# A change to a kernel

A Trainium2 kernel in Tile. Each change is traced through the code before it is run; then its result is given, and at the end why.

## The inputs

From the reference program:

~~~python
D_MODEL = 1024
BATCH = 1
SEQ = 256
DEPTH = 2
HEAD_DIM = 64
ROPE_THETA = 10000.0
NORM_EPS = 1e-6
D_FF = 4 * D_MODEL
Q_BLOCK = 128
A_HEADS = D_MODEL // (2 * HEAD_DIM)
IDX_HEADS = 4
DSA_TOPK = 256
B_HEADS = D_MODEL // (2 * HEAD_DIM)
B_KV_GROUPS = 2
CMP_BLOCK = 32
CMP_STRIDE = 16
CMP_HIDDEN = 256
SLC_BLOCK = 64
SLC_TOPN = 16
WINDOW = 512
C_HEADS = D_MODEL // (2 * HEAD_DIM)
EVEN_SPLITS = (A_HEADS * HEAD_DIM, HEAD_DIM, HEAD_DIM, IDX_HEADS * HEAD_DIM, HEAD_DIM, IDX_HEADS, B_HEADS * HEAD_DIM, 6 * B_KV_GROUPS * HEAD_DIM, 3 * B_HEADS)
EVEN_IN = sum(EVEN_SPLITS)
EVEN_MIX = (A_HEADS + B_HEADS) * HEAD_DIM
ODD_MIX = C_HEADS * 2 * HEAD_DIM
ODD_IN = 3 * ODD_MIX
N_MIXERS = 2
N_POOL_LAYERS = (DEPTH + 1) // 2
N_MOBA_LAYERS = DEPTH // 2
POOL_WINDOWS = (2, 4, 8, 16)
N_POOL_GROUPS = len(POOL_WINDOWS)
POOL_GROUP = D_MODEL // N_POOL_GROUPS
N_HEADS = D_MODEL // HEAD_DIM
MOBA_BLOCK = 256
MOBA_TOPK = 3
Q_CHUNK = 128
NUM_BUCKETS = 32
EPS = 1e-6
def setup_inputs(seed=0):
    out = dict(first_inputs(seed))
    for name, value in second_inputs(seed + 1).items():
        if name != "x":
            out[name + "_2"] = value
    return out
def setup_inputs(seed=0):
    import zlib
    import numpy as np
    out = dict(_drawn_inputs(seed))
    spreads = {}
    factors = {'even_cmp_pe': 8.0,
     'odd_lambda': 8.0,
     'norm_mix_2': 8.0,
     'norm_mlp_2': 4.654,
     'pool_scale_2': 4.25,
     'norm_final_2': 7.892,
     'rel_bias_2': 4.937}
    for name, (base, spread) in spreads.items():
        noise = np.random.default_rng([zlib.crc32(name.encode()), seed]).standard_normal(out[name].shape)
        drawn = base * np.exp(spread * noise) if base else spread * noise
        out[name] = jnp.asarray(drawn.astype(out[name].dtype))
    for name, factor in factors.items():
        out[name] = (out[name] * factor).astype(out[name].dtype)
    return out
~~~

## The kernel

This version passes the check below. Parts that the changes do not touch are left out, as marked.

~~~python
import math
from collections import deque
from contextlib import ExitStack
import concourse.bass as bass
import concourse.tile as tile
from concourse import mybir
from concourse._compat import with_exitstack
F32 = mybir.dt.float32
F32R = mybir.dt.float32r
BF16 = mybir.dt.bfloat16
I32 = mybir.dt.int32
AF = mybir.ActivationFunctionType
ALU = mybir.AluOpType
AX = mybir.AxisListType
D = 1024
T = 256
NK = 8
EPS = 1e-6
NEG = -1e30
LAMBDA_INIT = 0.8 - 0.6 * math.exp(-0.3)
C0_W = 476
K_ID, K_C, K_S, K_CM, K_M2, K_DG, K_BM = 0, 128, 256, 384, 414, 798, 926
K_END = 934
V_MIX0, V_MIX1, V_MLP0, V_MLP1, V_FIN, V_MIX0B, V_MIX1B, V_MLP0B, V_MLP1B, V_PS, V_FINB = range(11)
PIECE, PIECE_ATT, RAW_RING, WP_RING = 1024, 512, 4, 3
AHEAD = 2
SUMS_AT, ROWS_AT, HID_AT, HOOK_AT = 8, 4, 10, 8
F_TOPK = 2.4
F_NSA, F_DSA = (0.45, 0.45), (0.7, 0.7)
F_DIFF0, F_DIFF1 = (0.7, 0.7), (0.6, 0.6)
F_MOBA0, F_MOBA1 = (0.8, 0.8), (0.6, 0.6)
class Background:
    def __init__(self):
        self.q = []
    def add(self, gen, front=False):
        e = [gen, 0.0]
        self.q.insert(0 if front else len(self.q), e)
        return e
    def elapse(self, us):
        for e in self.q:
            e[1] -= us
    def step(self):
        e = next((e for e in self.q if e[1] <= 0), None)
        if e is None:
            e = min(self.q, key=lambda e: e[1])
            self.elapse(e[1])
        e[1] = 0.0
        try:
            v = next(e[0])
        except StopIteration:
            self.q = [o for o in self.q if o is not e]
            return 0.0
        if v < 0:
            e[1] = -v
            return 0.0
        self.elapse(v)
        e[1] = 0.0
        return v
    def fill(self, us):
        while us > 0 and self.q:
            us -= self.step()
    def finish(self, e=None):
        while self.q if e is None else any(o is e for o in self.q):
            self.step()
@with_exitstack
def two_blocks_kernel(ctx: ExitStack, tc: tile.TileContext, A, out):
    nc = tc.nc
    ctx.enter_context(tc.manual_schedule())
    pool = lambda name, bufs, **k: ctx.enter_context(tc.tile_pool(name=name, bufs=bufs, **k))
    const = pool("const", 1)
    big = pool("big", 1)
    rawp = pool("rawp", RAW_RING)
    wp = pool("wp", WP_RING)
    gp = pool("gp", 2)
    work = pool("work", 15)
    small = pool("small", 4)
    PS = bass.MemoryType.PSUM
    acc_p = pool("acc_p", 4, space=PS)
    mm_p = pool("mm_p", 2, space=PS)
    tp_p = pool("tp_p", 1, space=PS)
    pv_p = pool("pv_p", 1, space=PS)
    dram = pool("dram", 1, space=bass.MemoryType.DRAM)
    V, S, G, PE = nc.vector, nc.scalar, nc.gpsimd, nc.tensor
    bg = Background()
    fill = bg.fill
    def act(o, i, func=AF.Copy, **k):
        S.activation(o, i, func, **k)
    def tt(o, a, b, op, eng=None):
        (eng or V).tensor_tensor(o, a, b, op=op)
    def stt(o, a, s, b, op0, op1, **k):
        V.scalar_tensor_tensor(o, a, s, b, op0=op0, op1=op1, **k)
    def ts(o, a, s0, s1, op0, op1=None):
        if op1 is None:
            V.tensor_scalar(o, a, s0, None, op0=op0)
        else:
            V.tensor_scalar(o, a, s0, s1, op0=op0, op1=op1)
    def w2k(dt=F32, n=512, name="w2k"):
        return work.tile([128, n], dt, tag="w2k", name=name)
    def sm(n, tag, bufs=4):
        return small.tile([128, n], F32, tag=tag, bufs=bufs, name=tag)
    def att(n, name, dt=F32):
        return big.tile([128, n], dt, tag=name, name=name)
    def mm(ps, a, b, start, stop):
        PE.matmul(ps, a, b, start=start, stop=stop, skip_group_check=True)
    def mm3(ps, a, b, first, last):
        mm(ps, a[0], b[0], first, False)
        mm(ps, a[0], b[1], False, False)
        mm(ps, a[1], b[0], False, last)
    x = big.tile([128, NK, T], F32, name="x")
    xh = big.tile([128, NK, T + 2], F32R, name="xh")
    xl = big.tile([128, NK, T + 2], F32R, name="xl")
    vecs = const.tile([128, 11, 8], F32, name="vecs")
    kc = const.tile([128, K_END], F32, name="kc")
# ... lines 114 to 117 left out
    ones = const.tile([128, 128], F32, name="ones")
    ident16 = const.tile([128, 128], BF16, name="ident16")
    diag16 = const.tile([128, 128], BF16, name="diag16")
    pet = const.tile([128, 2, 16], F32, name="pet")
    w2t = const.tile([128, 2, 2, 64], F32, name="w2t")
    subg = const.tile([128, 1], F32, name="subg")
    bmod = const.tile([128, 96], F32, name="bmod")
    ccol = const.tile([128, 8], F32, name="ccol")
    cact = const.tile([128, D], F32, name="cact")
    mod = const.tile([128, 96], F32, name="mod")
    items = []
    def want(key, ap, n=2048):
        items.append((key, ap, n))
    for c, n in ((0, C0_W), (1, 512), (3, 256), (None, 0), (2, 512), (4, 512)):
        if c is None:
# ... lines 133 to 139 left out
    def want_mlp(name, up, down, o):
        for s in range(16 + AHEAD):
            if s < 16:
                want((name, "u", s), up[o + s])
            if s >= AHEAD:
                want((name, "d", s - AHEAD), down[o + s - AHEAD])
# ... lines 146 to 164 left out
    class Weights:
        def __init__(self):
            self.raw, self.hl = {}, {}
            self.cur = -1
            self.i = self.o = 0
            self.lows = deque()
            self.size = PIECE
        def load(self, i):
            if i < len(items):
                _, ap, n = items[i]
                self.raw[i] = rawp.tile([128, 2048], F32, tag="raw", name="raw")
                nc.sync.dma_start(self.raw[i][:, :n], ap)
        def high(self):
# ... lines 178 to 183 left out
            if o == 0:
                self.hl[i] = (wp.tile([128, 2048], F32R, tag="whi", name="whi"),
                              wp.tile([128, 2048], F32R, tag="wlo", name="wlo"))
            act(self.hl[i][0][:, o:e], self.raw[i][:, o:e])
            self.lows.append((i, o, e))
            self.i, self.o = (i + 1, 0) if e == n else (i, e)
        def low(self):
            i, o, e = self.lows.popleft()
            hi, lo = self.hl[i]
            tt(lo[:, o:e], self.raw[i][:, o:e], hi[:, o:e].bitcast(F32), ALU.subtract)
            if e == items[i][2]:
                del self.raw[i]
                self.load(i + RAW_RING)
        def piece(self):
            self.high()
            if len(self.lows) > 1:
                self.low()
        def progress(self, frac):
            t = self.cur + WP_RING - 1
            while self.i < len(items) and (self.i < t or (self.i == t and self.o < frac * items[t][2])):
                self.piece()
            if frac == 1.0:
                while self.lows:
                    self.low()
        def get(self, *key):
            self.cur += 1
            assert items[self.cur][0] == key, (items[self.cur][0], key)
            while self.i <= self.cur:
                self.high()
            while self.lows and self.lows[0][0] <= self.cur:
                self.low()
            self.hl.pop(self.cur - 1, None)
            if self.raw.pop(self.cur - 1, None) is not None:
                self.load(self.cur - 1 + RAW_RING)
            n = items[self.cur][2]
            if key[0] == "w1":
                return self.raw[self.cur]
            return [t[:, :n] for t in self.hl[self.cur]]
    W = Weights()
    class Modulation:
        def __init__(self):
            self.t, self.n = {}, 0
        def load(self, i):
            if i < 96:
                self.t[i] = gp.tile([128, D], F32, tag="graw", name="graw")
                nc.sync.dma_start(self.t[i], A["w_mod"][i])
        def start(self):
            self.load(0)
            self.load(1)
            t = sm(8, "silu", 1)
            act(t, ccol, AF.Exp, scale=-1.0)
            yield -1.0
            ts(t, t, 1.0, None, ALU.add)
            V.reciprocal(t, t)
            tt(t, t, ccol, ALU.mult)
            for h in range(2):
                dg = diag(t[:, 4 * h:4 * h + 4], 4)
                yield -1.5
                rw = as_rows(dg)
                yield 0.9
                act(cact[:, h * 512:(h + 1) * 512], rw)
        def step(self):
            i = self.n
            if i < 96:
                self.n += 1
                raw = self.t.pop(i)
                stt(raw, raw, 1.0, cact, ALU.mult, ALU.mult, accum_out=mod[:, i:i + 1])
                self.load(i + 2)
    M = Modulation()
    def scaled_split(k, g):
        scaled_high(k, g)
        scaled_low(k, g)
    def scaled_high(k, g):
        act(xh[:, k, :T], x[:, k, :], AF.Copy, scale=g)
    def scaled_low(k, g):
        stt(xl[:, k, :T], x[:, k, :], g, xh[:, k, :T].bitcast(F32), ALU.mult, ALU.subtract)
    def rsqrt(ss, n, scale):
        v = sm(8, "rs_v")[:, :n]
        ts(v, ss, scale, EPS, ALU.mult, ALU.add)
        return rsqrt_of(v, n)
    def rsqrt_of(v, n):
        t = sm(8, "rs_t")[:, :n]
        y = sm(8, "rs_y")[:, :n]
        ts(t.bitcast(I32), v.bitcast(I32), 1, None, ALU.logical_shift_right)
        ts(y.bitcast(I32), t.bitcast(I32), -1.0, float(0x5f3759df), ALU.mult, ALU.add)
        ts(v, v, -0.5, None, ALU.mult)
        for _ in range(3):
            tt(t, y, y, ALU.mult)
            tt(t, t, v, ALU.mult)
            stt(y, t, 1.5, y, ALU.add, ALU.mult)
        return y
    def diag(r, n):
        dg = w2k(name="dg")[:, :n * 128]
        tt(dg.rearrange("p (a t) -> p a t", a=n), ident[:, None, :].to_broadcast([128, n, 128]),
           r[:, :, None].to_broadcast([128, n, 128]), ALU.mult)
        return dg
    def ps_tile(p, name):
        return p.tile([128, 512], F32, tag={acc_p: "acc", mm_p: "mm", tp_p: "tp", pv_p: "pv"}[p], name=name)
    def as_rows(dg, p=tp_p):
        n = dg.shape[1]
        ps = ps_tile(p, "rw")
        mm(ps[:, :n], ones, dg, True, True)
        return ps[:, :n]
    def pair(j):
        return x[:, 2 * j:2 * j + 2, :].rearrange("p a t -> p (a t)")
    class Stats:
        def __init__(self, w=None, p=tp_p):
            self.ps, self.w, self.sq, self.p = None, w, {}, p
            self.m = 1 if w is None else w.shape[2]
        def square(self, j):
            self.sq[j] = w2k(name="sq")
            act(self.sq[j], pair(j), AF.Square)
            if j in (1, 2) and self.w is None:
                tt(self.sq[0], self.sq[0], self.sq.pop(j), ALU.add, G)
        def sum(self, j):
            if j not in self.sq:
                return
            sq = self.sq.pop(j)
            if self.ps is None:
                self.ps = ps_tile(self.p, "ss")
            m = self.m
            for i in range(2):
                wk = ones[:, 0:1] if self.w is None else self.w[:, 2 * j + i, :]
                for b in range(2):
                    mm(self.ps[:, b * m:(b + 1) * m], sq[:, i * T + b * 128:i * T + (b + 1) * 128], wk,
                       j == 0 and i == 0 and b == 0, j == 3 and i == 1)
        def sums(self):
            for j in range(4):
                self.sum(j)
        def cols(self):
            return self.ps[:, :2 * self.m]
        def rstd(self, name):
            y = small.tile([128, 2], F32, tag=name, bufs=1, name=name)
            V.tensor_copy(y, rsqrt(self.cols(), 2, 1.0 / D))
            return y
    def run(gen, at=None):
        n = 0
        while True:
            try:
                next(gen)
            except StopIteration as e:
                return e.value
            n += 1
            if at and n in at:
                at[n]()
    def g_tok(key, w):
        ps = [acc_p.tile([128, 512], F32, tag="acc", name="pj") for _ in range(2)]
        for it in range(2):
            hi, lo = (t.rearrange("p (k n) -> p k n", k=4) for t in W.get(*key, it))
            for kk in range(4):
                k = 4 * it + kk
                for b in range(2):
                    sl = slice(b * 128, (b + 1) * 128)
                    mm3(ps[b][:, :w], (xh[:, k, sl], xl[:, k, sl]), (hi[:, kk, :], lo[:, kk, :]),
                        k == 0, k == NK - 1)
                    W.progress((2 * kk + b + 1) / 8)
                    yield 0.65 * w / 512
        return ps
# ... lines 342 to 358 left out
    class Gather:
        def __init__(self, n):
            self.n, self.i = n, 0
            self.ps = None
        def gen(self, key, parts):
            hi, lo = (t.rearrange("p (k m n) -> p k m n", k=2, m=8) for t in W.get(*key))
            if self.ps is None:
                self.ps = [acc_p.tile([128, 512], F32, tag="acc", name="dn") for _ in range(4)]
# ... lines 367 to 375 left out
    def shifted(ps, rb, scale, o):
        t = w2k(name="sc")
        bias = sm(2, "bias")
        for m in range(2):
            sl = slice(m * T, (m + 1) * T)
            tt(t[:, sl], ps[m][:, :T], rb, ALU.mult)
            ts(bias[:, m:m + 1], ps[m][:, T:T + 1], scale or 1.0, None, ALU.mult)
        for m in range(2):
            sl = slice(m * T, (m + 1) * T)
            act(o[:, sl], t[:, sl], AF.Identity if scale else AF.Relu, bias=bias[:, m:m + 1], scale=scale or 1.0)
    def mlp(name, st, shift, hook=lambda s, part: None):
        g = Gather(16)
        parts, R = {}, {}
        W.size = PIECE
        def sums():
            st.sums()
            R["dg"] = diag(rsqrt(st.cols(), 2, 1.0 / D), 2)
        def rows():
            rb = R["rb"] = att(T, "rb")
            V.tensor_copy(rb, as_rows(R["dg"], acc_p))
            hidden(0)
        def hidden(s):
            ps = P.pop(s)
            r = w2k(name="r")
            if shift:
                shifted(ps, R["rb"], None, r)
            else:
                stt(r.rearrange("p (a t) -> p a t", a=2), ps.rearrange("p (a t) -> p a t", a=2), 0.0, b2(R["rb"]),
                    ALU.max, ALU.mult)
            hh = w2k(F32R, name="hh")
            act(hh, r, AF.Square)
            act(r, r, AF.Square)
            parts[s] = (hh, r)
        def lower(s):
            hh, r = parts[s]
            hl = w2k(F32R, name="hl")
            tt(hl, r, hh.bitcast(F32), ALU.subtract)
            parts[s] = [(hh[:, i * T:(i + 1) * T], hl[:, i * T:(i + 1) * T]) for i in range(2)]
        P = {}
# ... lines 415 to 431 left out
        W.size = PIECE_ATT
        return g
    def b2(r):
        return r[:, None, :].to_broadcast([128, 2, T])
    def rope(ps, c0, nh, Ct, St, o):
        v = ps[:, c0:c0 + nh * 64].rearrange("p (h d) -> p h d", d=64)
        t1 = w2k(name="t1")[:, :nh * 64].rearrange("p (h d) -> p h d", d=64)
        t2 = w2k(name="t2")[:, :nh * 64].rearrange("p (h d) -> p h d", d=64)
        tt(t1, v, Ct[:, None, :].to_broadcast([128, nh, 64]), ALU.mult)
        tt(t2[:, :, 0:32], v[:, :, 32:64], St[:, None, 0:32].to_broadcast([128, nh, 32]), ALU.mult)
        tt(t2[:, :, 32:64], v[:, :, 0:32], St[:, None, 32:64].to_broadcast([128, nh, 32]), ALU.mult)
        tt(o.rearrange("p (h d) -> p h d", d=64), t1, t2, ALU.add, G)
    def transposes(srcs, dst):
        for i in range(0, len(srcs), 2):
            n = min(2, len(srcs) - i)
            ps = tp_p.tile([128, 512], F32, tag="tp", name="tps")
            for j in range(n):
                for b in range(2):
                    PE.transpose(ps[:, j * T + b * 128:j * T + (b + 1) * 128], srcs[i + j][b], ident)
            act(dst[:, i * T:(i + n) * T], ps[:, :n * T])
    def scale_p(p, r):
        ts(p[:, 0:256], p[:, 0:256], r[:, 1:2], None, ALU.mult)
        ts(p[:, 256:384], p[:, 256:384], r[:, 0:1], None, ALU.mult)
    class Unit:
        def __init__(self, q, k, biases=None, tb=None, norm=None, fin=None, vec_evac=False):
            self.q, self.k, self.biases, self.tb, self.norm, self.fin = q, k, biases, tb, norm, fin
            self.vec_evac = vec_evac
        def scores(self):
            ps = mm_p.tile([128, 512], F32, tag="mm", name="sc")
            msk = self.biases is not None
            mm(ps[:, 0:256], self.q[:, 128:256], self.k, True, not msk)
            mm(ps[:, 256:384], self.q[:, 0:128], self.k[:, 0:128], False, not msk)
            if msk:
                (b1, c1), b0 = self.biases
                mm(ps[:, c1:256], ident16, b1, False, True)
                mm(ps[:, 256:384], ident16, b0, False, True)
            self.ps = ps
        def top(self):
            ps = self.ps
            nm = self.nm = sm(2, "nm")
            if self.tb is None:
                src = ps
                V.tensor_reduce(nm[:, 1:2], ps[:, 0:256], AX.X, ALU.max, negate=True)
                V.tensor_reduce(nm[:, 0:1], ps[:, 256:384], AX.X, ALU.max, negate=True)
            else:
                src = w2k(name="lg")
# ... lines 478 to 484 left out
        def exp(self):
            src, nm = self.src, self.nm
            self.p = w2k(name="p")
            self.l = sm(2, "l")
            act(self.p[:, 0:256], src[:, 0:256], AF.Exp, bias=nm[:, 1:2], accum_out=self.l[:, 1:2])
            act(self.p[:, 256:384], src[:, 256:384], AF.Exp, bias=nm[:, 0:1], accum_out=self.l[:, 0:1])
        def normalise(self):
            r = sm(2, "r")
            V.reciprocal(r, self.l)
            if self.norm is None:
                scale_p(self.p, r)
            else:
                self.p = self.norm(self.p, r)
        def transpose(self):
            self.tps = None
            if self.p is not None:
                p = self.p
                ps = self.tps = tp_p.tile([128, 512], F32, tag="tp", name="pT")
                PE.transpose(ps[:, 0:128], p[:, 256:384], ident)
                PE.transpose(ps[:, 128:256], p[:, 0:128], ident)
                PE.transpose(ps[:, 256:384], p[:, 128:256], ident)
        def evac(self):
            if self.tps is not None:
                self.pT = w2k(name="pTs")
                if self.vec_evac:
                    V.tensor_copy(self.pT[:, 0:384], self.tps[:, 0:384])
                else:
                    act(self.pT[:, 0:384], self.tps[:, 0:384])
    post = deque()
    def attend(units, f1, f2):
        n = len(units)
        for i in range(n + 3):
            if i < n:
                units[i].scores()
                bg.elapse(0.75)
            fill(f1)
            if 2 <= i < n + 2:
                units[i - 2].transpose()
                bg.elapse(0.35)
            if i < n:
                units[i].top()
            if 2 <= i < n + 2:
                units[i - 2].evac()
            if i < n:
                units[i].exp()
            if 1 <= i <= n:
                units[i - 1].normalise()
            if post:
                post.popleft()()
            if i >= 3 and units[i - 3].fin:
                units[i - 3].fin(units[i - 3])
                bg.elapse(0.7)
            fill(f2)
        while post:
            post.popleft()()
            fill(f1 + f2)
    def pv_pair(ps, pTs, vs, first, last):
        for i in range(2):
            mm(ps[64 * i:64 * i + 64, 0:T], vs[i][0], pTs[i][:, 0:256], first, False)
        for i in range(2):
            mm(ps[64 * i:64 * i + 64, 128:256], vs[i][1], pTs[i][:, 256:384], False, last)
    def o_split(ps, oh, ol):
        act(oh, ps)
        tt(ol, ps, oh.bitcast(F32), ALU.subtract)
        return oh, ol
    def o_tiles():
        return [big.tile([128, 4, T], F32R, tag=t, name=t) for t in ("opA", "opB")]
    half_rows = [slice(64 * g, 64 * g + 64) for g in range(2)]
    causal = ((diag16, 128), diag16)
    dup = lambda t, c: t[:, None, c:c + 64].to_broadcast([128, 2, 64])
    def tok_tabs(r):
        tabs = small.tile([128, 4, 2, 64], F32, tag="tabs", bufs=1, name="tabs")
        for b in range(2):
            for i, (t, f) in enumerate(((ropeC, 1.0), (ropeS, 1.0), (ropeC, 0.125), (ropeS, 0.125))):
                ts(tabs[:, i, b, :], t[:, b, :], r[:, b:b + 1], f, ALU.mult, ALU.mult)
        return tabs
    def rope8(ps, tabs, t0):
        ro = []
        for b in range(2):
            o = w2k(name="ro")
            rope(ps[b], 0, 8, tabs[:, t0, b, :], tabs[:, t0 + 1, b, :], o)
            ro.append(o)
        return lambda n0, n1: [[ro[b][:, 128 * i:128 * i + 128] for b in range(2)] for i in range(n0, n1)]
    G.memset(ones, 1.0)
# ... lines 569 to 571 left out
    W.raw[0] = rawp.tile([128, 2048], F32, tag="raw", name="raw")
# ... lines 573 to 586 left out
    W.size = C0_W
# ... lines 588 to 593 left out
    W.size = PIECE
# ... lines 595 to 597 left out
    opA, opB = o_tiles()
    l0 = att(1152, "z")
    ka, ki, ks, kw = (l0[:, 256 * i:256 * i + 256] for i in range(4))
    va = l0[:, 1024:1152].rearrange("p (b d) -> p b d", b=2)
    wi = small.tile([128, 2, 4], F32, tag="wi", bufs=1, name="wi")
    gate = small.tile([128, 2, 24], F32, tag="gate", bufs=1, name="gate")
    gv = gate.rearrange("p b (h c) -> p b h c", c=3)
    qi = att(512, "dq1")
    qb = att(1024, "dq0")
    qa = att(1024, "dk0")
    vsw = att(512, "dv0").rearrange("p (b d) -> p b d", b=2)
    L = {}
    def g_turned(ps, t0, dst, flag):
        t = rope8(ps, L["tabs"], t0)
        yield -5.0
        for i in range(2):
            transposes(t(2 * i, 2 * i + 2), dst[i])
            yield 0.44
        L[flag] = True
    halves_of = lambda t: (t[:, 0:512], t[:, 512:1024])
    def g_main():
        ps = yield from g_tok(("c", 1), 512)
        bg.add(g_turned(ps, 0, (qi, l0[:, 512:1024]), "qi"), True)
        ps = yield from g_tok(("c", 3), 256)
        for b in range(2):
            act(vsw[:, b, :], ps[b][:, 0:256], AF.Copy, scale=L["rt"][:, b:b + 1])
        while not L.get("X"):
            yield -0.3
        hps = acc_p.tile([128, 512], F32, tag="acc", name="hps")
        for c in range(2):
            X = L["X"][c]
            for it in range(2):
                w1 = W.get("w1", c, it)
                for kk in range(8):
                    k = 8 * it + kk
                    sl = slice(kk * 256, (kk + 1) * 256)
                    xs = slice(k * 30, k * 30 + 30)
                    mm(hps[0:30, c * 256:(c + 1) * 256], X[:, xs], w1[:, sl], c == 0 and k == 0, k == 15)
                    W.progress((kk + 1) / 8)
                    yield 0.24
        L["cmp"] = bg.add(g_cmp(hps), True)
        ps = yield from g_tok(("c", 2), 512)
        bg.add(g_turned(ps, 2, halves_of(qb), "qb"), True)
        ps = yield from g_tok(("c", 4), 512)
        bg.add(g_turned(ps, 2, halves_of(qa), "qa"), True)
    def g_prep():
        yield -2.5
        kik = work.tile([128, 512], F32, tag="w2k", name="kik")
        for b in range(2):
            for i in range(2):
                act(kik[:, (2 * i + b) * 128:(2 * i + b + 1) * 128].rearrange("p (a d) -> p a d", a=2),
                    dup(L["kcr"][b], 128 + 64 * i))
        dds = []
        for c, src in ((0, L["kcr"]), (1, L["vct"])):
            dd = work.tile([128, 512], F32, tag="w2k", name="dd")
            dds.append(dd)
            for b in range(2):
                for g in range(2):
                    act(dd[:, (2 * b + g) * 128:(2 * b + g + 1) * 128].rearrange("p (a d) -> p a d", a=2),
                        dup(src[b], 64 * g))
        yield -1.0
        transposes([[kik[:, 256:384], kik[:, 384:512]], [kik[:, 0:128], kik[:, 128:256]]], l0[:, 0:512])
        yield 0.44
        L["ki"] = True
        Xs = []
        for c in range(2):
            dd = dds[c]
            ps = tp_p.tile([128, 512], F32, tag="tp", name="cps")
            for g in range(2):
                for b in range(2):
                    PE.transpose(ps[:, g * T + b * 128:g * T + (b + 1) * 128],
                                 dd[:, (2 * b + g) * 128:(2 * b + g + 1) * 128], ident)
            X = work.tile([128, 16, 2, 15], F32, tag="w2k", name="X")
            for par in range(2):
                rows = half_rows[par]
                for g in range(2):
                    base = ps[rows, g * T + par:g * T + par + 1]
                    src_ap = bass.AP(tensor=base.tensor, offset=base.offset, ap=[base.ap[0], [2, 16], [16, 15]])
                    tt(X[rows, :, g, :], src_ap, pet[rows, c, :, None].to_broadcast([64, 16, 15]), ALU.add)
            Xs.append(X.rearrange("p k g n -> p (k g n)"))
            yield 0.44
        L["X"] = Xs
    def g_cmp(hps):
        hsb = w2k(name="hsb")
        act(hsb[0:30, :], hps[0:30, :])
        yield -1.0
        htp = tp_p.tile([128, 512], F32, tag="tp", name="htp")
# ... lines 685 to 703 left out
        cps = tp_p.tile([128, 512], F32, tag="tp", name="cps2")
        for g in range(2):
            for f in range(2):
                mm(cps[half_rows[g], 0:15], w2t[:, 0, f, :], hx[:, 32 * f + 15 * g:32 * f + 15 * g + 15],
                   f == 0, f == 1)
        kct = small.tile([128, 16], F32, tag="kct", bufs=1, name="kct")
        V.tensor_copy(kct[:, 0:15], cps[:, 0:15])
        vps = tp_p.tile([128, 512], F32, tag="tp", name="vps")
        for f in range(2):
            mm(vps[0:120, 0:64], hrep[:, f].rearrange("p g j n -> p (g j n)"), w2t[:, 1, f, :], f == 0, f == 1)
        vcz = L["vcz"] = work.tile([128, 8, 64], F32, tag="w2k", name="vcz")
        tt(vcz[0:120], vps[0:120, None, 0:64].to_broadcast([120, 8, 64]),
           kc[0:120, K_BM:K_BM + 8, None].to_broadcast([120, 8, 64]), ALU.mult)
        while not L.get("qb"):
# ... lines 718 to 720 left out
        for g in range(2):
            rows = half_rows[g]
            ps = mm_p.tile([128, 512], F32, tag="mm", name="scc")
            for b in range(2):
                for j in range(4):
                    o = (b * 4 + j) * 15
                    mm(ps[:, o:o + 15], qb[rows, j * T + b * 128:j * T + (b + 1) * 128], kct[rows, 0:15],
                       b == 0 and j == 0, True)
            tt(pc[:, 0:240].rearrange("p (b g h n) -> p b g h n", b=2, g=2, h=4)[:, :, g],
               ps[:, 0:120].rearrange("p (b h n) -> p b h n", b=2, h=4),
# ... lines 731 to 746 left out
        ps = tp_p.tile([128, 512], F32, tag="tp", name="pcT")
        for b in range(2):
            PE.transpose(ps[0:120, b * 128:(b + 1) * 128], pc[:, b * 120:(b + 1) * 120], ident)
        pct = L["pct"] = w2k(name="pct")
        V.tensor_copy(pct[0:120, 0:256], ps[0:120, 0:256])
    bg.add(g_main())
    fill(0.6)
# ... lines 754 to 758 left out
    for b in range(2):
        ps = proj0[b]
        r = rt[:, b:b + 1]
        Ck, Sk = tabs[:, 0, b, :], tabs[:, 1, b, :]
        o = w2k(name="kr")
        L["kcr"].append(o)
        rope(ps, 0, 2, Ck, Sk, o[:, 0:128])
        rope(ps, 256, 1, Ck, Sk, o[:, 128:192])
        rope(ps, 348, 1, Ck, Sk, o[:, 192:256])
        vc = w2k(name="vc")[:, 0:128]
        act(vc, ps[:, 128:256], AF.Copy, scale=r)
        L["vct"].append(vc)
        act(va[:, b, :], ps[:, 412:476], AF.Copy, scale=r)
        ts(wi[:, b, :], ps[:, 320:324], r, None, ALU.mult)
# ... lines 773 to 776 left out
    W.size = PIECE_ATT
    bg.add(g_prep(), True)
    bias16 = small.tile([128, 384], BF16, tag="bias16", bufs=1, name="bias16")
    dsa_bias = ((bias16[:, 0:256], 0), bias16[:, 256:384])
    def g_top():
        sc = work.tile([128, 512], F32, tag="w2k", name="score")
        m2 = kc[:, K_M2:K_M2 + 384]
        halves = (slice(0, 256), slice(256, 384))
        while not L.get("qi") or not L.get("ki"):
            yield -0.3
        for h in range(4):
            rows = half_rows[h % 2]
            q = qi[rows, (h // 2) * T:(h // 2 + 1) * T]
            ps = mm_p.tile([128, 512], F32, tag="mm", name="sci")
            mm(ps[:, 0:256], q[:, 128:256], ki[rows, :], True, True)
            mm(ps[:, 256:384], q[:, 0:128], ki[rows, 0:128], False, True)
            rl = w2k(name="rl")
            act(rl[:, 0:384], ps[:, 0:384], AF.Relu)
            yield 0.65
            yield -1.0
            for b, sl in ((1, halves[0]), (0, halves[1])):
                if h == 0:
                    ts(sc[:, sl], rl[:, sl], wi[:, b, 0:1], None, ALU.mult)
                else:
                    stt(sc[:, sl], rl[:, sl], wi[:, b, h:h + 1], sc[:, sl], ALU.mult, ALU.add)
        dgm = kc[:, K_DG:K_DG + 128]
        tt(sc[:, 128:256], sc[:, 128:256], dgm, ALU.add)
        tt(sc[:, 256:384], sc[:, 256:384], dgm, ALU.add)
        selw = work.tile([128, 512], F32, tag="w2k", name="selw")
        src = sc
        for it in range(8):
            m8 = [sm(8, "m8") for _ in halves]
            for i, sl in enumerate(halves):
                V.max(m8[i], src[:, sl])
            for i, sl in enumerate(halves):
                V.match_replace(selw[:, sl], m8[i], src[:, sl], -3e38)
            src = selw
            yield -F_TOPK
        for sl in halves:
            tt(selw[:, sl], selw[:, sl], sc[:, sl], ALU.not_equal)
            stt(bias16[:, sl], selw[:, sl], 1e30, m2[:, sl], ALU.mult, ALU.add)
    bg.add(g_top(), True)
    while not L.get("qb"):
        bg.step()
    ga = Gather(4)
    parts = []
    def nsa_units():
        us = []
        O = {}
        for c in range(4):
            for i, kk in ((1, ks), (2, kw)):
                for g in range(2):
                    def norm(p, r, c=c, g=g, i=i):
                        tt(r, r, gv[:, :, c + 4 * g, i], ALU.mult)
                        scale_p(p, r)
                        return p
                    def fin(u, c=c, i=i):
                        if i == 1:
                            O[c] = pv_p.tile([128, 512], F32, tag="pv", name="o")
                        ps = O[c]
                        o = (i - 1) * 128
                        pv_pair(ps, [u.peer.pT, u.pT],
                                [[vsw[:, b, o + 64 * g:o + 64 * g + 64] for b in range(2)] for g in range(2)],
                                i == 1, False)
                        if i == 2:
                            bg.finish(L["cmp"])
                            for g in range(2):
                                mm(ps[half_rows[g], 0:T], L["vcz"][0:120, c + 4 * g, :], L["pct"][0:120, 0:T],
                                   False, True)
                            parts.append(o_split(ps[:, :T], opA[:, c, :], opB[:, c, :]))
                    u = Unit(qb[half_rows[g], c * T:(c + 1) * T], kk[half_rows[g], :], causal, norm=norm,
                             fin=fin if g else None, vec_evac=g == 0)
                    if g:
                        u.peer = us[-1]
                    us.append(u)
        return us
    def dsa_units():
        us = []
        for c in range(4):
            for g in range(2):
                def fin(u, c=c):
                    ps = pv_p.tile([128, 512], F32, tag="pv", name="o")
                    pv_pair(ps, [u.peer.pT, u.pT], [[va[:, b, :] for b in range(2)]] * 2, True, True)
                    parts.append(o_split(ps[:, :T], xh[:, c, :T], xl[:, c, :T]))
                    if c % 2:
                        i = 2 + c // 2
                        bg.add(ga.gen(("out0", i), parts[2 * i:2 * i + 2]))
                u = Unit(qa[half_rows[g], c * T:(c + 1) * T], ka[half_rows[g], :], dsa_bias,
                         fin=fin if g else None, vec_evac=g == 0)
                if g:
                    u.peer = us[-1]
                us.append(u)
        return us
    bg.add(M.start())
    attend(nsa_units(), *F_NSA)
    bg.finish()
    for i in range(2):
# ... lines 874 to 876 left out
    def res_plain(ga, g, st):
        for j in range(5):
            if j < 4:
                tt(pair(j), ga.ps[j], pair(j), ALU.add)
                for k in (2 * j, 2 * j + 1):
                    scaled_high(k, g[:, k:k + 1])
                st.square(j)
            if j:
                for k in (2 * j - 2, 2 * j - 1):
                    scaled_low(k, g[:, k:k + 1])
        return st
    def mod_step(s, part):
        if s > 2 and (part < 2 or s % 2):
            M.step()
# ... lines 891 to 893 left out
    G.dma_start(lamt, bass.AP(tensor=A["lam"].tensor, offset=A["lam"].offset, ap=[[0, 128], [64, 4], [1, 64]]))
    opA, opB = o_tiles()
    dT = {(h, n): att(1024, f"d{n}{h}") for h in range(2) for n in "qkv"}
    L = {}
    def g_d(half, j):
        ps = yield from g_tok(("d", half, j), 512)
# ... lines 900 to 915 left out
    TB = att(4096, "z").rearrange("p (h j) -> p h j", h=16)
    def t5_bias():
        ps = tp_p.tile([128, 512], F32, tag="tp", name="t5")
        mm(ps[0:16, 0:384], rbt, oht[0], True, True)
        tv = w2k(name="tv")
        tt(tv[0:16, 0:384], ps[0:16, 0:384], oht[1][0:16, :], ALU.add)
        tdr = dram.tile([16, 128, 384], F32, name="tdr")
        G.dma_start(tdr, tv[0:16, None, 0:384].to_broadcast([16, 128, 384]))
        G.dma_start(TB, bass.AP(tensor=tdr.tensor, offset=tdr.offset + 127,
                                ap=[[383, 128], [128 * 384, 16], [1, 256]]))
# ... lines 926 to 945 left out
    def diff_units(half):
        us = []
        vd = dT[half, "v"].rearrange("p (b d) -> p b d", b=2)
        B = {}
        def subln(hp):
            osb, sq = B[hp]
            def d1():
                ps = pv_p.tile([128, 512], F32, tag="pv", name="oss")
                for i in range(4):
                    mm(ps[:, i:i + 1], sq[:, i * 128:(i + 1) * 128], ones[:, 0:1], i == 0, True)
                B["dg", hp] = diag(rsqrt(ps[:, 0:4], 4, 1.0 / 128), 4)
            def d2():
                stt(osb, osb, gsub, as_rows(B["dg", hp]), ALU.mult, ALU.mult)
                oh, ol = (t[:, 2 * hp:2 * hp + 2, :T] for t in ((opA, opB) if half == 0 else (xh, xl)))
                o3 = osb.rearrange("p (a t) -> p a t", a=2)
                act(oh, o3)
                tt(ol, o3, oh.bitcast(F32), ALU.subtract)
                oparts.append([(oh[:, i, :], ol[:, i, :]) for i in range(2)])
                if half:
                    bg.add(ga.gen(("out1", 2 + hp), oparts[-1]))
            post.extend((d1, d2))
        for h in range(4):
            for c in range(2):
                def norm0(p, r, key=h):
                    B["p", key] = p, r
                    return None
                def norm1(p, r, key=h):
                    p0, r0 = B.pop(("p", key))
                    nl = sm(2, "nl")
                    ts(nl, r, nlam, None, ALU.mult)
                    scale_p(p, nl)
                    for sl, i in ((slice(0, 256), 1), (slice(256, 384), 0)):
                        stt(p0[:, sl], p0[:, sl], r0[:, i:i + 1], p[:, sl], ALU.mult, ALU.add)
                    return p0
                def fin(u, h=h):
                    hp, hh = divmod(h, 2)
                    if hh == 0:
                        B[hp] = w2k(name="osb"), w2k(name="sqo")
                    osb, sq = B[hp]
                    ps = pv_p.tile([128, 512], F32, tag="pv", name="o")
                    mm(ps[:, 0:T], vd[:, 0, h * 128:(h + 1) * 128], u.pT[:, 0:256], True, False)
                    mm(ps[:, 128:256], vd[:, 1, h * 128:(h + 1) * 128], u.pT[:, 256:384], False, True)
                    act(osb[:, hh * T:(hh + 1) * T], ps[:, 0:T])
                    act(sq[:, hh * T:(hh + 1) * T], ps[:, 0:T], AF.Square)
                    if hh:
                        subln(hp)
                rows = half_rows[c]
                us.append(Unit(dT[half, "q"][rows, h * T:(h + 1) * T], dT[half, "k"][rows, h * T:(h + 1) * T], causal,
                               norm=norm1 if c else norm0, fin=fin if c else None))
        return us
    post.append(t5_bias)
    attend(diff_units(0), *F_DIFF0)
    for t in rest:
# ... lines 999 to 1003 left out
    fw = small.tile([128, 8, 2], F32, tag="fw", bufs=1, name="fw")
    V.tensor_copy(fw[:, :, 0], ones[:, 0:8])
    tt(fw[:, :, 1], vecs[:, V_FIN, :], vecs[:, V_FIN, :], ALU.mult)
    pmt = [att(1024, f"dv{j}")[:, 0:768].rearrange("p (a n) -> p a n", a=2) for j in range(2)]
    for j in range(4):
        G.dma_start(pmt[j // 2][:, j % 2, :], A["pool_m"][j])
    def mods_of(l):
        ml = mod[:, 48 * l:48 * l + 48]
        tt(ml, ml, bmod[:, 48 * l:48 * l + 48], ALU.add)
        m = ml.rearrange("p (s k) -> p s k", k=8)
        a1, a2 = sm(8, f"a1_{l}", 1), sm(8, f"a2_{l}", 1)
        stt(a1, m[:, 1, :], 1.0, vecs[:, V_MIX0B + l, :], ALU.add, ALU.mult)
        stt(a2, m[:, 4, :], 1.0, vecs[:, V_MLP0B + l, :], ALU.add, ALU.mult)
        return a1, m[:, 0, :], m[:, 2, :], a2, m[:, 3, :], m[:, 5, :]
    MM = {}
    ga1, gps = sm(8, "ga1", 1), sm(8, "gps", 1)
    srh, srl = (t.rearrange("p a t -> p (a t)").rearrange("p (k n) -> p k n", k=8) for t in o_tiles())
    def mods0(s, part):
        mod_step(s, part)
        if s == 14 and part == 1:
            MM[0] = mods_of(0)
            a1, sh1, g1 = MM[0][:3]
            tt(ga1, a1, vecs[:, V_FIN, :], ALU.mult)
            tt(gps, g1, vecs[:, V_PS, :], ALU.mult)
            act(srh, sh1[:, :, None].to_broadcast([128, 8, 128]))
            tt(srl, sh1[:, :, None].to_broadcast([128, 8, 128]), srh.bitcast(F32), ALU.subtract)
    def mods1(s, part):
        mod_step(s, part)
        if s == 15 and part == 2:
            MM[1] = mods_of(1)
    g = mlp("mlp1", res_plain(ga, vecs[:, V_MLP1, :], Stats(p=acc_p)), False, mods0)
    def shift_cols(sh):
        sh2 = sh[:, :, None].to_broadcast([128, 8, 2])
        act(xh[:, :, T:], sh2)
        tt(xl[:, :, T:], sh2, xh[:, :, T:].bitcast(F32), ALU.subtract)
# ... lines 1039 to 1054 left out
    hi, lo = (t.rearrange("p (g k n) -> p g k n", g=4, k=2) for t in W.get("pool"))
    z = [att(1024, f"d{n}0") for n in "qk"]
    zps = []
    for gg in range(2):
        zp = [ps_tile(p, "zp") for p in ((mm_p, mm_p), (tp_p, pv_p))[gg]]
        zps.append(zp)
        for e in range(2):
            g_ = 2 * gg + e
# ... lines 1063 to 1069 left out
    for gg in range(2):
        ps = ps_tile(acc_p, "zs")
# ... lines 1072 to 1078 left out
        act(t, ps)
        zsh.append(t)
        stf.sum(2 * gg)
        stf.sum(2 * gg + 1)
# ... lines 1083 to 1088 left out
    for gg in range(2):
        for b in range(2):
            stt(z[b][:, gg * 512:(gg + 1) * 512], zps[gg][b], r4[:, 2 + b:3 + b], zsh[gg], ALU.mult, ALU.add)
        if gg == 0:
            dg = diag(r4[:, 0:2], 2)
    yps = [ps_tile(acc_p, "yp") for _ in range(4)]
    for j in range(4):
        for i in range(2):
            o = (2 * j + i) * 128
            pm = pmt[j // 2][:, j % 2, :]
            mm(yps[j][:, i * T:(i + 1) * T], z[0][:, o:o + 128], pm[:, 0:256], i == 0, False)
            mm(yps[j][:, i * T + 128:(i + 1) * T], z[1][:, o:o + 128], pm[:, 256:384], False, True)
        if j == 0:
# ... lines 1102 to 1110 left out
    R = {}
    def sums():
        st.sums()
        R["dg"] = diag(rsqrt(st.cols(), 2, 1.0 / D), 2)
    def rows():
        R["rb"] = att(T, "rb")
        V.tensor_copy(R["rb"], as_rows(R["dg"], acc_p))
    def normed_in_place(k, r):
        t = w2k(name="mn")[:, :T]
        stt(t, x[:, k, :], a1[:, k:k + 1], r, ALU.mult, ALU.mult)
        act(xh[:, k, :T], t, AF.Identity, bias=sh1[:, k:k + 1])
        stt(xl[:, k, :T], t, sh1[:, k:k + 1], xh[:, k, :T].bitcast(F32), ALU.add, ALU.subtract)
    pools = ((mm_p, mm_p), (tp_p, pv_p), (acc_p, acc_p), (acc_p, acc_p))
    P = []
# ... lines 1125 to 1135 left out
    def g_m(half):
        for w in range(2 if half else 0):
            for i in range(2):
                ps = yield from g_ch("qk", half, w, i)
                act(dT[half, "qk"[w]][:, i * 512:(i + 1) * 512], ps, AF.Copy, scale=1.0 if w else 0.125)
        ps = yield from g_tok(("v", half), 512)
        for b in range(2):
            act(dT[half, "v"][:, b * 512:(b + 1) * 512], ps[b])
# ... lines 1144 to 1147 left out
    def moba_units(half):
# ... lines 1149 to 1151 left out
        for c in range(4):
            for g in range(2):
                def fin(u, c=c):
                    ps = pv_p.tile([128, 512], F32, tag="pv", name="o")
                    pv_pair(ps, [u.peer.pT, u.pT],
                            [[vd[:, b, (2 * c + g) * 64:(2 * c + g + 1) * 64] for b in range(2)] for g in range(2)],
                            True, True)
                    parts.append(o_split(ps[:, :T], oh[:, c, :T], ol[:, c, :T]))
                    if half and c % 2:
                        i = 2 + c // 2
                        bg.add(ga.gen(("o2", i), parts[2 * i:2 * i + 2]))
# ... lines 1163 to 1181 left out
    rw = as_rows(diag(rsqrt(st.cols(), 2, 1.0 / D), 2))
# ... lines 1183 to 1186 left out
def _consts():
# ... lines 1188 to 1194 left out
    C = np.concatenate([cos, cos], 1).reshape(2, 128, 64).transpose(1, 0, 2)
# ... lines 1196 to 1224 left out
def _arrays(i):
    import numpy as np
    c = np.ascontiguousarray
    def vec(a):
        return a.reshape(8, 128).T
    def up(w):
        return w.reshape(8, 128, -1, 2, 128).transpose(2, 1, 0, 3, 4).reshape(-1, 128, 2048)
    def rows(w):
        return w.reshape(-1, 2, 128, 1024).transpose(0, 2, 1, 3).reshape(-1, 128, 2048)
    def tok(w):
        n = w.shape[1]
        return w.reshape(2, 4, 128, n).transpose(0, 2, 1, 3).reshape(2, 128, 4 * n)
    k, t5, pm = _consts()
    A = {"consts": k, "t5": t5, "pool_m": pm}
# ... lines 1239 to 1245 left out
    qa, ka, va, qi, ki, wi, qb, kvb, gb = (w[:, o[j]:o[j + 1]] for j in range(9))
# ... lines 1247 to 1280 left out
def kernel(**inputs):
# ... lines 1282 to 1287 left out
    for n, a in arrays.items():
        feed[f"in_{n}_dram"] = a
        A[n] = nc.dram_tensor(f"in_{n}_dram", a.shape, mybir.dt.from_np(a.dtype), kind="ExternalInput").ap()
    out = nc.dram_tensor("out_0_dram", (128, NK, T), F32, kind="ExternalOutput").ap()
# ... lines 1292 to 1297 left out
~~~

## The check

Each version is built for the chip and then run in the instruction-level simulator with its race detector on. The run must end, and the outputs must be finite and agree with the reference within bounds. A version can fail by a data race, a semaphore race, a deadlock, NaN or inf, wrong values, a read of memory that it has not written, or a refusal by the build. The simulator fills memory that was never written with NaN and refuses most reads of bytes that still belong to an earlier tile. Tile gives a tile its slot at its first write; tiles of one tag take their slots in the order in which the code first writes them, while other ready work may be reordered; a deadlock over slots is found when the kernel is built.

## Change 1, to the kernel above

~~~diff
--- before.py
+++ after.py
@@ -25,6 +25,7 @@
 PIECE, PIECE_ATT, RAW_RING, WP_RING = 1024, 512, 4, 3
 AHEAD = 2
 SUMS_AT, ROWS_AT, HID_AT, HOOK_AT = 8, 4, 10, 8
+PREP0, PREP1 = 4.0, 3.0
 F_TOPK = 2.4
 F_NSA, F_DSA = (0.45, 0.45), (0.7, 0.7)
 F_DIFF0, F_DIFF1 = (0.7, 0.7), (0.6, 0.6)
@@ -169,6 +170,7 @@
             self.i = self.o = 0
             self.lows = deque()
             self.size = PIECE
+            self.lag = 0.0
         def load(self, i):
             if i < len(items):
                 _, ap, n = items[i]
@@ -200,9 +202,10 @@
                 self.low()
         def progress(self, frac):
             t = self.cur + WP_RING - 1
+            frac -= self.lag
             while self.i < len(items) and (self.i < t or (self.i == t and self.o < frac * items[t][2])):
                 self.piece()
-            if frac == 1.0:
+            if frac == 1.0 - self.lag:
                 while self.lows:
                     self.low()
         def get(self, *key):
@@ -433,14 +436,14 @@
         return g
     def b2(r):
         return r[:, None, :].to_broadcast([128, 2, T])
-    def rope(ps, c0, nh, Ct, St, o):
+    def rope(ps, c0, nh, Ct, St, o, eng=G):
         v = ps[:, c0:c0 + nh * 64].rearrange("p (h d) -> p h d", d=64)
         t1 = w2k(name="t1")[:, :nh * 64].rearrange("p (h d) -> p h d", d=64)
         t2 = w2k(name="t2")[:, :nh * 64].rearrange("p (h d) -> p h d", d=64)
         tt(t1, v, Ct[:, None, :].to_broadcast([128, nh, 64]), ALU.mult)
         tt(t2[:, :, 0:32], v[:, :, 32:64], St[:, None, 0:32].to_broadcast([128, nh, 32]), ALU.mult)
         tt(t2[:, :, 32:64], v[:, :, 0:32], St[:, None, 32:64].to_broadcast([128, nh, 32]), ALU.mult)
-        tt(o.rearrange("p (h d) -> p h d", d=64), t1, t2, ALU.add, G)
+        tt(o.rearrange("p (h d) -> p h d", d=64), t1, t2, ALU.add, eng)
     def transposes(srcs, dst):
         for i in range(0, len(srcs), 2):
             n = min(2, len(srcs) - i)
@@ -602,7 +605,11 @@
     wi = small.tile([128, 2, 4], F32, tag="wi", bufs=1, name="wi")
     gate = small.tile([128, 2, 24], F32, tag="gate", bufs=1, name="gate")
     gv = gate.rearrange("p b (h c) -> p b h c", c=3)
-    qi = att(512, "dq1")
+    qi_vcz = att(1024, "dq1")
+    qi, vcz = qi_vcz[:, 0:512], qi_vcz[:, 512:1024].rearrange("p (h d) -> p h d", d=64)
+    xw = att(1024, "dk1")
+    tops = att(1024, "dv1")
+    sc, selw, pct = tops[:, 0:384], tops[:, 384:768], tops[:, 768:1024]
     qb = att(1024, "dq0")
     qa = att(1024, "dk0")
     vsw = att(512, "dv0").rearrange("p (b d) -> p b d", b=2)
@@ -635,13 +642,16 @@
                     mm(hps[0:30, c * 256:(c + 1) * 256], X[:, xs], w1[:, sl], c == 0 and k == 0, k == 15)
                     W.progress((kk + 1) / 8)
                     yield 0.24
+                if it < c:
+                    bg.add(M.start(), True)
+                    W.lag = 0.5
         L["cmp"] = bg.add(g_cmp(hps), True)
         ps = yield from g_tok(("c", 2), 512)
         bg.add(g_turned(ps, 2, halves_of(qb), "qb"), True)
         ps = yield from g_tok(("c", 4), 512)
         bg.add(g_turned(ps, 2, halves_of(qa), "qa"), True)
     def g_prep():
-        yield -2.5
+        yield -PREP0
         kik = work.tile([128, 512], F32, tag="w2k", name="kik")
         for b in range(2):
             for i in range(2):
@@ -655,7 +665,7 @@
                 for g in range(2):
                     act(dd[:, (2 * b + g) * 128:(2 * b + g + 1) * 128].rearrange("p (a d) -> p a d", a=2),
                         dup(src[b], 64 * g))
-        yield -1.0
+        yield -PREP1
         transposes([[kik[:, 256:384], kik[:, 384:512]], [kik[:, 0:128], kik[:, 128:256]]], l0[:, 0:512])
         yield 0.44
         L["ki"] = True
@@ -667,14 +677,14 @@
                 for b in range(2):
                     PE.transpose(ps[:, g * T + b * 128:g * T + (b + 1) * 128],
                                  dd[:, (2 * b + g) * 128:(2 * b + g + 1) * 128], ident)
-            X = work.tile([128, 16, 2, 15], F32, tag="w2k", name="X")
+            X = xw[:, 480 * c:480 * c + 480].rearrange("p (k g n) -> p k g n", k=16, g=2)
             for par in range(2):
                 rows = half_rows[par]
                 for g in range(2):
                     base = ps[rows, g * T + par:g * T + par + 1]
                     src_ap = bass.AP(tensor=base.tensor, offset=base.offset, ap=[base.ap[0], [2, 16], [16, 15]])
                     tt(X[rows, :, g, :], src_ap, pet[rows, c, :, None].to_broadcast([64, 16, 15]), ALU.add)
-            Xs.append(X.rearrange("p k g n -> p (k g n)"))
+            Xs.append(xw[:, 480 * c:480 * c + 480])
             yield 0.44
         L["X"] = Xs
     def g_cmp(hps):
@@ -711,7 +721,6 @@
         vps = tp_p.tile([128, 512], F32, tag="tp", name="vps")
         for f in range(2):
             mm(vps[0:120, 0:64], hrep[:, f].rearrange("p g j n -> p (g j n)"), w2t[:, 1, f, :], f == 0, f == 1)
-        vcz = L["vcz"] = work.tile([128, 8, 64], F32, tag="w2k", name="vcz")
         tt(vcz[0:120], vps[0:120, None, 0:64].to_broadcast([120, 8, 64]),
            kc[0:120, K_BM:K_BM + 8, None].to_broadcast([120, 8, 64]), ALU.mult)
         while not L.get("qb"):
@@ -747,7 +756,6 @@
         ps = tp_p.tile([128, 512], F32, tag="tp", name="pcT")
         for b in range(2):
             PE.transpose(ps[0:120, b * 128:(b + 1) * 128], pc[:, b * 120:(b + 1) * 120], ident)
-        pct = L["pct"] = w2k(name="pct")
         V.tensor_copy(pct[0:120, 0:256], ps[0:120, 0:256])
     bg.add(g_main())
     fill(0.6)
@@ -762,9 +770,9 @@
         Ck, Sk = tabs[:, 0, b, :], tabs[:, 1, b, :]
         o = w2k(name="kr")
         L["kcr"].append(o)
-        rope(ps, 0, 2, Ck, Sk, o[:, 0:128])
-        rope(ps, 256, 1, Ck, Sk, o[:, 128:192])
-        rope(ps, 348, 1, Ck, Sk, o[:, 192:256])
+        rope(ps, 0, 2, Ck, Sk, o[:, 0:128], V)
+        rope(ps, 256, 1, Ck, Sk, o[:, 128:192], V)
+        rope(ps, 348, 1, Ck, Sk, o[:, 192:256], V)
         vc = w2k(name="vc")[:, 0:128]
         act(vc, ps[:, 128:256], AF.Copy, scale=r)
         L["vct"].append(vc)
@@ -779,7 +787,6 @@
     bias16 = small.tile([128, 384], BF16, tag="bias16", bufs=1, name="bias16")
     dsa_bias = ((bias16[:, 0:256], 0), bias16[:, 256:384])
     def g_top():
-        sc = work.tile([128, 512], F32, tag="w2k", name="score")
         m2 = kc[:, K_M2:K_M2 + 384]
         halves = (slice(0, 256), slice(256, 384))
         while not L.get("qi") or not L.get("ki"):
@@ -802,7 +809,6 @@
         dgm = kc[:, K_DG:K_DG + 128]
         tt(sc[:, 128:256], sc[:, 128:256], dgm, ALU.add)
         tt(sc[:, 256:384], sc[:, 256:384], dgm, ALU.add)
-        selw = work.tile([128, 512], F32, tag="w2k", name="selw")
         src = sc
         for it in range(8):
             m8 = [sm(8, "m8") for _ in halves]
@@ -818,6 +824,7 @@
     bg.add(g_top(), True)
     while not L.get("qb"):
         bg.step()
+    W.lag = 0.0
     ga = Gather(4)
     parts = []
     def nsa_units():
@@ -841,7 +848,7 @@
                         if i == 2:
                             bg.finish(L["cmp"])
                             for g in range(2):
-                                mm(ps[half_rows[g], 0:T], L["vcz"][0:120, c + 4 * g, :], L["pct"][0:120, 0:T],
+                                mm(ps[half_rows[g], 0:T], vcz[0:120, c + 4 * g, :], pct[0:120, 0:T],
                                    False, True)
                             parts.append(o_split(ps[:, :T], opA[:, c, :], opB[:, c, :]))
                     u = Unit(qb[half_rows[g], c * T:(c + 1) * T], kk[half_rows[g], :], causal, norm=norm,
@@ -867,7 +874,6 @@
                     u.peer = us[-1]
                 us.append(u)
         return us
-    bg.add(M.start())
     attend(nsa_units(), *F_NSA)
     bg.finish()
     for i in range(2):
~~~

### Trace

1. The hunks in order.
 - Constants `PREP0, PREP1 = 4.0, 3.0`: generator delays only.
 - `self.lag` in `Weights`, and `progress` with `frac -= self.lag`: amount of weight splitting per step (tags `whi`, `wlo`, `raw`).
 - `rope(..., eng=G)`: engine of the final add.
 - `qi`, `vcz` in `att(1024, "dq1")`; `xw` in tag `dk1`; `sc`, `selw`, `pct` in tag `dv1`.
 - `g_main`: `bg.add(M.start(), True)` and `W.lag = 0.5` inside the compression loop; this moves users of `tp_p`, `w2k`, `gp`.
 - `g_prep`: new delays, X as halves of `xw`.
 - `g_cmp`, `g_top`: the work tiles for `vcz`, `pct`, `sc`, `selw` disappear.
 - Three `rope` calls on V; `W.lag = 0.0` after `qb`; the old `bg.add(M.start())` removed.

2. The new tiles. `xw[:, 480*c:480*c+480]` ends at 960 of 1024, and 16·2·15 = 480. `sc` takes 0:384, `selw` 384:768, `pct` 768:1024; all accesses stay within 384, 384 and 256 columns. `vcz` is 8·64 = 512 columns. Writes and reads of `vcz` and `pct` both use rows 0:120. X rows 0:64 and 64:128 are both written by the two `par` passes. Every read has a writer.

3. Do the reused tags collide with the later `dT` tiles? `dT` uses `dq1`, `dk1`, `dv1` at 1024 columns, so slot sizes do not grow. `dT` is first written after `attend(nsa_units(), *F_NSA)` and `bg.finish()`, which end `g_top`, `g_cmp` and the users of `vcz`. No overlap in code order.

4. Names: `sc`, `selw`, `pct`, `vcz` are now closures. The printed bodies of `g_top` and `g_cmp` no longer assign them, so no unbound local arises. Part of `g_cmp` is left out.

5. `frac == 1.0 - self.lag`: with lag 0.5 the last call gives 1.0 − 0.5 = 0.5, equal; the other steps give at most 0.375. With lag 0 nothing changes. An item left half split is finished by `self.i < t` after the next `get`, or by `while self.i <= self.cur: self.high()`. The order of pieces is kept.

6. The add on V: three SBUF operands, all starting at partition 0. The Trainium skill's Vector page warns of two SBUF inputs in different quadrants; here they are in the same one. Legal.

7. `M.start` contains the one printed place where a generator gives up control with a PSUM tile unread: `rw = as_rows(dg)` writes a `tp` tile, then `yield 0.9`, then `act(cact[...], rw)`. `tp_p` has one buffer. Question: can another generator write a `tp` tile in that gap? The queue must be run by hand.

8. Times, counted from the positive yields. By the printed lines, after `fill(0.6)` the main generator has done one c1 step when the queue becomes [top, prep, main]. Prep resumes after 4.55 and again at 7.8, and finishes X at 9.12. By the same lines main ends c1 at 11.07, then adds `g_turned`, which starts at 11.395 and is ready at 16.395. By this count its two transposes end at 17.39 and set `qi`. Omitted lines 754–758 and 773–776 could shift these.

9. By this count `g_top` then runs four heads, each 0.65 plus a 1.0 wait filled by five main steps of 0.24. By this count it starts its first `V.max` round at 24.79, when main has done 21 of 32 compression steps. From there `g_top` yields only `-F_TOPK` and takes no time. By this count main reaches 24 steps, the end of c = 1, it = 0, at 25.51.

10. From here count t from 25.51. The next main step sees `0 < 1`, adds M at the front and runs step 25: t = 0.24. M runs `act(t, ccol, AF.Exp...)` and waits 1.0, so it is ready at 1.24. Main steps go to 0.48, 0.72, 0.96, 1.20, 1.44. M then makes `dg` and waits 1.5, ready at 2.94. Main takes the last two compression steps, t = 1.92.

11. Main's next step runs `L["cmp"] = bg.add(g_cmp(hps), True)`, so the queue is [cmp, M, top, main], and its first c2 step takes 0.65: t = 2.57. `g_cmp` runs `act(hsb[0:30, :], ...)` and yields −1.0, ready at 3.57. Main takes another 0.65: t = 3.22. Now M is ready and cmp has 0.35 left. M emits the `rw` matmul and yields 0.9: t = 4.12.

12. In `step`, `self.elapse(v)` has brought cmp to 0.35 − 0.9 = −0.55. `next((e for e in self.q if e[1] <= 0), None)` takes the first ready entry, which is cmp, ahead of M. So `htp = tp_p.tile([128, 512], F32, tag="tp", name="htp")` is the next `tp` tile, while `rw` still has its reader to come. The lines that write `htp` are in the left-out 685–703; later `cps` and `vps` also take `tp`.

13. Consequence. The slot of `rw` is free only after `act(cact...)`, which the code emits later than the write of `htp`. The kernel uses `tc.manual_schedule()`. PE's write of `htp` waits for an S instruction that comes later. If the copy out of `htp` or the hidden activation is on S, it precedes `act(cact...)` on S and waits for that PE write. Under `tc.manual_schedule()` each engine issues its instructions in the order in which the code wrote them, so such a cycle cannot open.

14. Does the earlier placement meet the same gap? There M was last in the queue, behind a main generator that is always ready, and began only after c4; `g_cmp` was then long past `htp`. The gap then lay against the units' transposes and `g_turned` in `attend`, a different interleaving. The new meeting with `g_cmp` follows from the move and from the front insertion.

15. How firm is the timing? M's offsets from main depend only on 0.24 and 0.65 steps while `g_top` is silent. The collision needs cmp to have between 0 and 0.9 left when `rw` is written; the value is 0.35, a margin of 0.35 or more on either side. A yield in 685–703 before `htp` is written would change it; that cannot be seen.

16. Weighing: the space, names, indices, lag and engine changes close. The remaining fault is the single `tp` slot, asked for by `htp` while `rw` awaits its read. It is fixed by the generator order, so it would be met when the build assigns slots, before any value is computed. The forecast is a deadlock over that slot, with doubt left by the hidden part of `g_cmp`.

Verdict before the run: it deadlocks (chance of passing: 32 in 100).

### Result

The version deadlocked.

~~~text
DeadlockException: Deadlock detected!
Tile htp_655 (needed by I-656, InstMatmult from kernel.py::696) is waiting for a slot of tag 'tp' of pool 'tp_p' (bufs=1); all of that tag's slots are held by rw_653.
Tile raw_689 (needed by I-690, InstDMACopy from kernel.py::178) is waiting for a slot of tag 'raw' (without tag= or offset=, a tile's tag is its name) of pool 'rawp' (bufs=4); all of that tag's slots are held by raw_583, raw_603, raw_605, raw_640.
If the tiles on a line above must be live at the same time, raise bufs= for their tag or give some of them another tag.
  line 1298, in kernel: with tile.TileContext(nc) as tc:
~~~

## Trying a fix

Steps 11 to 13 found this fault: htp_655 waits for the one 'tp' slot while rw_653 holds it across M's `yield 0.9`. The raw_689 line likely follows from that stall. One repair is a bank for `rw` that no waiting generator wants; `pv_p` is idle until `attend`.

~~~diff
--- before.py
+++ after.py
@@ -243,5 +243,5 @@
                 dg = diag(t[:, 4 * h:4 * h + 4], 4)
                 yield -1.5
-                rw = as_rows(dg)
+                rw = as_rows(dg, pv_p)
                 yield 0.9
                 act(cact[:, h * 512:(h + 1) * 512], rw)
~~~

With `rw` in `pv_p`, `htp` finds the `tp` slot free, and the gap can stay. The new risk is `O[c]`, which holds the only `pv` slot across fills. M should end about 7 after its start, while `qb` needs sixteen steps of 0.65 and a wait of 5.0 before `attend`. Doubt remains over left-out users of `pv_p` and over the `raw` line being a fault of its own. Chance of passing: 82 in 100.

The patched version passed the check.

The run confirms that `rw` was what kept `htp` waiting, and that the `raw` line was no separate fault; the patched version was not run on a chip. The patch cures the fault and keeps the whole change, the gap included. "`pv_p` is idle until `attend`" holds for the printed lines and guesses at the left-out ones. `O[c]` could meet a later `rw`, so the move still relies on M ending before `attend`.

## Why change 1 failed

A tile waits for a held slot of its tag; the rule comes from the message. With one buffer, a write whose slot is released only by a reader emitted later cannot be ordered when that reader is itself held behind work that needs the write. That the second half holds here through an instruction on S is inferred, since the lines that read `htp` are left out. Before the change only the queue order protected these lines: M was added at the back after `qb`, when `g_cmp` was past `htp`.

On a chip. The build stops while the instructions are being ordered, so no program exists and nothing reaches a chip.

The trace in hindsight. The forecast was right, and steps 11 to 13 decided it. Step 7 is false in "the one printed place where a generator gives up control with a PSUM tile unread": `g_tok` yields while its `pj` tiles are unread, and `g_main` while `hps` is. Those lie in the four-buffer `acc_p`, so the statement holds only for `tp` tiles. The times in steps 8 to 11 follow from the printed yields, but left-out lines could shift them. The message settles the doubt of step 15 about a yield before `htp`. Step 13's reader of `htp` on S rests on left-out lines.

To carry over. When a generator that writes a tile is moved to another place in a hand-ordered queue, check whether a yield stands between the tile's write and its last read, which generators that use the same tag can become ready in that gap, and whether the tiles then live need more buffers than the tag has.
